# A change to a kernel

A Trainium2 kernel in raw Bass. Each change is traced through the code before it is run; then its result is given, and at the end why.

## The inputs

From the reference program:

~~~python
D_MODEL = 1024
BATCH = 1
SEQ = 512
DEPTH = 2
DEC_BATCH = 8
DEC_SEQ = 4
PAST_LEN = 4096
PAGE_SIZE = 128
N_EVEN = (DEPTH + 1) // 2
N_ODD = DEPTH // 2
N_VMIX = max(N_ODD - 1, 0)
MIX_A = D_MODEL // 2
H_A = 4
DV_A = MIX_A // H_A
DK_A = DV_A // 2
KA_DIM = H_A * DK_A
GK_RANK = 16
GK_NORM = 16.0
MIX_B = D_MODEL - MIX_A
H_B = 4
DV_B = MIX_B // H_B
N_B = 128
KB_DIM = H_B * N_B
SPLIT_SIZES = (KA_DIM, KA_DIM, MIX_A, MIX_A, GK_RANK, KB_DIM, KB_DIM, MIX_B, MIX_B)
IN_EVEN = sum(SPLIT_SIZES)
CHUNK = 64
LB_FLOOR = 1e-20
N_C = 64
H_C = D_MODEL // N_C
D_DECAY_LORA = 64
D_AAA_LORA = 64
D_MV_LORA = 32
D_GATE_LORA = 128
FFN_DIM = -(-8 * D_MODEL // (3 * 256)) * 256
PLE_DIM = 256
RMS_EPS = 1e-6
GN_EPS = 64e-5
kernel_name = 'gla_hgrn2_rwkv7_hybrid_step'
~~~

The reference program's inputs, by name, type and shape:

~~~text
x_prompt: float32 [1, 512, 1024]
x_sample: float32 [8, 4, 1024]
p_prompt: float32 [2, 1, 512, 256]
p_sample: float32 [2, 8, 4, 256]
state_gla: float32 [1, 8, 4, 64, 128]
state_hgrn: float32 [1, 8, 4, 128, 128]
state_rwkv: float32 [1, 8, 16, 64, 64]
state_shift: float32 [1, 8, 1024]
norm_mix: float32 [2, 1024]
norm_ffn: float32 [2, 1024]
norm_ple: float32 [2, 1024]
norm_final: float32 [1024]
w_in_even: float32 [1, 1024, 3600]
w_gk2: float32 [1, 16, 256]
b_gk: float32 [1, 256]
gla_norm: float32 [1, 128]
hgrn_gamma: float32 [1, 512]
hgrn_norm: float32 [1, 128]
w_out_even: float32 [1, 1024, 1024]
rw_mu: float32 [1, 6, 1024]
rw_wr: float32 [1, 1024, 1024]
rw_wk: float32 [1, 1024, 1024]
rw_wv: float32 [1, 1024, 1024]
rw_wo: float32 [1, 1024, 1024]
rw_w0: float32 [1, 1024]
rw_w1: float32 [1, 1024, 64]
rw_w2: float32 [1, 64, 1024]
rw_a0: float32 [1, 1024]
rw_a1: float32 [1, 1024, 64]
rw_a2: float32 [1, 64, 1024]
rw_v0: float32 [0, 1024]
rw_v1: float32 [0, 1024, 32]
rw_v2: float32 [0, 32, 1024]
rw_g1: float32 [1, 1024, 128]
rw_g2: float32 [1, 128, 1024]
rw_kk: float32 [1, 1024]
rw_ka: float32 [1, 1024]
rw_rk: float32 [1, 16, 64]
rw_lnw: float32 [1, 1024]
rw_lnb: float32 [1, 1024]
w_ffn_gate: float32 [2, 1024, 2816]
w_ffn_up: float32 [2, 1024, 2816]
w_ffn_down: float32 [2, 2816, 1024]
w_ple: float32 [2, 256, 1024]
w_ple_gate: float32 [2, 1024, 1024]
~~~

## The kernel

This version passes the check below. Parts that the changes do not touch are left out, as marked.

~~~python
from contextlib import ExitStack
import numpy as np
import concourse.bass as bass
from concourse import mybir
F32 = mybir.dt.float32
F32R = mybir.dt.float32r
ACT = mybir.ActivationFunctionType
ALU = mybir.AluOpType
ds = bass.ds
P = 128
D = 1024
KT = D // P
TP = 512
NB, ST = 8, 4
TS = NB * ST
T = TP + TS
TH = T // 2
FFN = 2816
FT = FFN // P // 2
PLE = 256
RMS_EPS = 1e-6
HA, DKA, HB, NBK, DV = 4, 64, 4, 128, 128
# ... lines 23 to 28 left out
HC, NC = 16, 64
CO = 32
CP = 64
NCP = TP // CP
LEVELSP = 6
GN_EPS = 64e-5
class Signal:
    def __init__(self, sem, name, seen, known):
        self.sem, self.name, self.seen, self.known, self.n = sem, name, seen, known, 0
    def done(self, step):
        self.n += 1
        assert (self.name, step) not in self.seen, (self.name, step)
        self.seen[self.name, step] = self.n
        return self.sem, 1
    def loaded(self, step):
        self.n += 16
        self.seen[self.name, step] = self.n
        return self.sem, 16
    def at(self, step):
        if self.known is not None:
            return self.sem, self.known[self.name, step]
        return self.sem, 1
# ... lines 51 to 53 left out
VCOL = {}
# ... lines 55 to 106 left out
def trunk(nc, a, o, known, seen, stop=99):
    ctx = ExitStack()
    with ctx:
# ... lines 110 to 122 left out
        xh = xs[:, 0:KT * T].rearrange("p (k t) -> p k t", k=KT)
        xl = xs[:, KT * T:2 * KT * T].rearrange("p (k t) -> p k t", k=KT)
        raw = sb("w_raw", [P, 2, FT * P])
# ... lines 126 to 138 left out
        ps = ctx.enter_context(nc.psum_tensor("ps", [P, 8, 512], F32))
        def col(name, i=0):
            half, at, _ = VCOL[name]
            return vec[:, half, at + i:at + i + 1]
        raw_in = [sem("slabA_loaded"), sem("slabB_loaded")]
        head_ok = [sem("slabA_head"), sem("slabB_head")]
        rest_ok = [sem("slabA_rest"), sem("slabB_rest")]
        mm_ok = [sem("productA"), sem("productB")]
        bank_free = [sem("banksA_read"), sem("banksB_read")]
        x_free = sem("input_tile_read")
        def W(name, layer):
            return a[name][layer]
        w_in = W("w_in_even", 0)
        stages = {}
        order = []
        def stage(name, n, units):
            stages[name] = (n, units)
            order.append(name)
        X = (xh, xl)
        for name, n in (("f_b", 2), ("gk", 1), ("k_a", 1), ("q_a", 1), ("q_b", 2), ("v_a", 2), ("i_b", 2), ("g_a", 2),
                        ("g_b", 2)):
            if name == "gk":
                stage("gk", 1, [(w_in, EVEN_IN["gk"], 0, 0, KT, X)])
                continue
            stage(name, n, [(w_in, EVEN_IN[name], 256, 0, KT, X), (w_in, EVEN_IN[name] + 128, 256, 0, KT, X)])
        stage("w_out", 4, [(W("w_out_even", 0), 0, 256, 0, KT, X), (W("w_out_even", 0), 128, 256, 0, KT, X)])
# ... lines 165 to 169 left out
        plew = nc.alloc_sbuf_tensor_at("ple_weight_split", [P, 2, PLE // P, D], F32R, offset=base + 4 * PLEW)
        plew_raw = nc.alloc_sbuf_tensor_at("ple_weight_raw", [P, PLE // P, D], F32, offset=base + 4 * 24000)
        def tail_stages(i):
            for half in range(2):
                c = half * FT * P
                stage(f"up{i}{half}", FT, [(W("w_ffn_gate", i), c, 128, 0, KT, X), (W("w_ffn_up", i), c, 128, 0, KT, X)])
                stage(f"down{i}{half}", 4, [(W("w_ffn_down", i), 0, 256, c, FT, (hid[:, 0], hid[:, 1])),
# ... lines 177 to 186 stand in the diff
        tail_stages(1)
        used = {}
        ab = [0, 0]
        for name in order:
            used[name] = tuple(ab)
            n, units = stages[name]
            for s in range(len(units)):
# ... lines 194 to 203 left out
        def sp_stage(sp, name, between=None):
            n, units = stages[name]
            def load(i):
                for s, (w, c, step, row, kt, _) in enumerate(units):
                    use = used[name][s] + i
                    if not (isinstance(use, int) and use == 0):
                        sp.wait_ge(rest_ok[s], use)
                    src = w[row:row + kt * P, :].rearrange("(k p) n -> p k n", p=P)
                    sp.dma_start(raw[:, s, 0:kt * P].rearrange("p (k n) -> p k n", k=kt),
                                 src[:, :, ds(i * step + c, P)]).then_inc(raw_in[s], 16)
# ... lines 214 to 221 left out
        def act_head(act, name, s, i):
            use, kt = used[name][s] + i, stages[name][1][s][4]
            act.wait_ge(raw_in[s], 16 * use + 16)
            act.wait_ge(mm_ok[s], use)
            act.activation(wh[:, s, 0:kt * P], raw[:, s, 0:kt * P], ACT.Copy).then_inc(head_ok[s], 1)
        def dve_rest(dve, name, s, i):
            use, kt = used[name][s] + i, stages[name][1][s][4]
            dve.wait_ge(head_ok[s], use + 1)
            dve.tensor_tensor(wl[:, s, 0:kt * P], raw[:, s, 0:kt * P], wh[:, s, 0:kt * P].bitcast(F32),
                              ALU.subtract).then_inc(rest_ok[s], 1)
        def ahead(split, eng, name, s, i, last):
            if not last:
                split(eng, name, s, i + 1)
                return
            at = order.index(name) + 1
            while at < len(order) and len(stages[order[at]][1]) <= s:
                at += 1
            if at < len(order):
                split(eng, order[at], s, 0)
        def token_halves(name):
            return (slice(0, TP // 2), slice(TP // 2, T)) if name == "rw_v" else (slice(0, TH), slice(TH, T))
        def unit_products(pe, name, i, s, ready=None, freed=False, between=None):
            _, _, _, _, kt, (uh, ul) = stages[name][1][s]
            use = used[name][s] + i
            pe.wait_ge(head_ok[s], use + 1)
            pe.wait_ge(rest_ok[s], use + 1)
            pe.wait_ge(bank_free[s], use)
            for k in range(kt):
                if ready is not None:
                    ready(pe, k)
                for w, x, first in ((wh, uh, True), (wh, ul, False), (wl, uh, False)):
                    for h, half in enumerate(token_halves(name)):
                        mm = pe.matmul(ps[:, 2 * s + h, 0:half.stop - half.start], w[:, s, k * P:(k + 1) * P],
                                       x[:, k, half], start=first and k == 0, stop=k == kt - 1 and w is wl)
                if freed and k < kt - 1:
                    mm.then_inc(x_free, 1)
# ... lines 258 to 263 stand in the diff
                for s in range(len(units)):
                    unit_products(pe, name, i, s, freed=freed and last and s == len(units) - 1)
            first = 0
            if ready is not None:
                for s in range(len(units)):
                    unit_products(pe, name, 0, s, ready if s == 0 else None, freed and n == 1,
                                  between if s == 0 else None)
                first = 1
            each(pe, n, name, products, first)
        def out2(s):
            return ps[:, 2 * s:2 * s + 2, 0:TH]
        def two(ap):
            return ap.rearrange("p (h t) -> p h t", h=2)
# ... lines 277 to 357 left out
        def act_embed(act):
# ... lines 359 to 368 left out
            for rows, at in pieces:
                act.activation(token_rs[rows, at], token_rs[rows, at], ACT.Ln, bias=eps[rows, 0:1],
                               scale=1.0 / D).then_inc(*E0.act.done(f"ln{at.start}"))
# ... lines 372 to 600 left out
        def pe_even_in(pe):
            for u, (name, i, s, last) in enumerate(even_units):
                between = (lambda: value_rows(pe, u - 1)) if u - 1 in value_tile else None
# ... lines 604 to 1032 left out
        def act_chunks(act):
# ... lines 1034 to 1071 left out
            act.activation(rstd_s, ps[:, 0, 8 * TS:16 * TS].rearrange("p (h t) -> p h t", h=8), ACT.Ln, bias=eps_rms,
                           scale=1.0 / DV).then_inc(*E5.act.done("ms"))
            for first in (0, 4):
                for h in range(first, first + 4):
                    act.wait_ge(*E5.pe.at(f"m{h}"))
                    act.activation(factor[:, h, :], ps[:, 3 + 4 * (h % 2), 0:TP], ACT.Ln, bias=eps_rms,
                                   scale=1.0 / DV).then_inc(*E5.act.done(f"m{h}"))
# ... lines 1079 to 1084 left out
        def dve_chunks(dve):
            for c in range(NCE):
                for kt in range(KTILES):
                    src = ps[:, kv_bank(c, kt), (kt % 4) * DV:(kt % 4 + 1) * DV]
# ... lines 1089 to 1257 left out
        def tail_of(i):
            S = Section(f"ple_in{i}")
            last = [(bank_free[s], used[f"up{i}0"][s]) for s in range(2)]
# ... lines 1261 to 1347 left out
            tiles = [(j, j // 2, j % 2) for j in range(8)]
            def pe_ple(pe):
                for j, it, s in tiles:
                    unit_products(pe, name, it, s, tile_ready(norm_p) if j == 0 else None,
                                  between=(lambda: pe_mean(pe, norm_p)) if j == 0 else None)
# ... lines 1353 to 1402 left out
        F = Section("final")
# ... lines 1404 to 1416 left out
        def act_final(act):
            gained(act, KT - 1)
            act.wait_ge(*F.pe.at("mean"))
            for rows, at in ((slice(0, P), slice(0, 4)), (slice(0, TS), slice(4, 5))):
                act.activation(norm_y.rs[rows, at], ps[rows, 7, at], ACT.Ln, bias=eps[rows, 0:1],
                               scale=1.0 / D).then_inc(*F.act.done(f"ln{at.start}"))
# ... lines 1423 to 1489 left out
        DECAY = float(np.exp(-0.5))
        O0 = Section("odd_mix")
        O1 = Section("odd_proj")
# ... lines 1493 to 1495 left out
        a_of = lambda t: tiles_k[:, t, 0:T]
        r_of = lambda t: tiles_k[:, t, T:2 * T]
        rows_p = tiles_k[:, :, 0:2 * TP]
        keys_p = lambda t, b: tiles_k[:, t, 0:2 * TP].rearrange("p (n s t) -> p n s t", n=NCP, s=2)[:, :, b ^ t % 2, :]
        keys_s = lambda t, b: tiles_k[:, t, 2 * TP + b * TS:2 * TP + (b + 1) * TS]
        qrF = mix[:, 8704:17408].rearrange("p (i s t) -> p i s t", i=KT, s=2)
        by64 = lambda ap: ap.rearrange("p (n t) -> p n t", t=CP)
        dx = cols(17408, KT, T)
# ... lines 1504 to 1506 left out
        xn = cols(21760, KT, T)
# ... lines 1508 to 1510 left out
        ymix = cols(SC0, 2, T)
        t1, t2, e1, e2 = (cols(SC0 + (2 + i) * T, T) for i in range(4))
        gs = cols(SC0 + 6 * T, T)
        omka = mix[:, SC0 + 7 * T:SC0 + 7 * T + KT]
# ... lines 1515 to 1519 left out
        wc = raw[:, :, D + TH:D + TH + 96].rearrange("p s (i n) -> p s i n", i=4)
        down_x, down_dx = ([r_of(at + k // 4)[:, k % 4 * P:(k % 4 + 1) * P] for k in range(KT)] for at in (6, 4))
        low2 = [nc.alloc_sbuf_tensor_at(f"odd_low_rank_{k}", [P, 3 * P], F32, offset=at + 4 * (D + FT * P * slot))
# ... lines 1523 to 1527 left out
        s16 = tab[0:HC, 0:T]
# ... lines 1529 to 1532 left out
        hsel = tab[:, 928:1056].rearrange("p (k h) -> p k h", k=KT)
        batO = tab[:, 1056:1064]
        lvP = odd_levels[:, :].rearrange("p (l t) -> p l t", l=LEVELSP)
        def pool_low(pool):
            for i in range(2):
                pool.wait_ge(mm_ok[i], used["ple0"][i])
            pool.dma_start(tab[:, 0:1064], a["odd_tables"]).then_inc(*O0.dma.loaded("tab"))
            pool.dma_start(odd_levels[:, :], a["odd_levels"]).then_inc(*O0.dma.loaded("levels"))
            for m, name in enumerate(("rw_w1", "rw_a1")):
                for k in (0, 4):
                    at = r_of(6 + k // 4)[:, 0:4 * P].rearrange("p (k n) -> p k n", k=4)
                    pool.dma_start(at[:, :, 64 * m:64 * m + 64], a[name][0][k * P:(k + 4) * P, :].rearrange(
                        "(k p) n -> p k n", p=P)).then_inc(*O0.dma.loaded(f"{name}{k}"))
            for k in range(3):
                at = slice(3 * P * k, min(3 * P * (k + 1), D))
                for r, name in ((slice(0, 64), "rw_w2"), (slice(64, P), "rw_a2")):
                    pool.dma_start(low2[k][r, 0:at.stop - at.start], a[name][0][:, at]).then_inc(
                        *O0.dma.loaded("all" if k == 2 and name == "rw_a2" else f"{name}{k}"))
            pool.wait_ge(*O0.dma.at("all"))
            for k in range(KT):
                for m, at in ((0, 1), (1, 4)):
                    side = slice(64 * m, 64 * m + 64)
                    pool.tensor_scalar(down_dx[k][:, side], down_x[k][:, side], col("rw_mu", 8 * at + k), None,
                                       ALU.mult).then_inc(*O0.pool.done(f"down{k}{m}"))
        low_tiles = {2: ((2, 0), (4, 1), (6, 2)), 3: ((1, 3), (3, 4), (5, 5)), 4: ((1, 6), (4, 7))}
        t_of = lambda i: (t1, t2, e1, e2)[i % 4]
        def pe_r(pe):
            for s in range(2):
                pe.wait_ge(head_ok[s], used["rw_r"][s] + 1)
                pe.wait_ge(rest_ok[s], used["rw_r"][s] + 1)
                pe.wait_ge(bank_free[s], used["rw_r"][s])
            pe.wait_ge(*O0.dma.at("all"))
            pe.wait_ge(*O0.pool.at(f"down{KT - 1}1"))
            for q in range(KT + 4):
                if q < KT:
                    pe.wait_ge(*O0.dve.at(f"dx{q}"))
                    for w, x in ((down_x, xn), (down_dx, dx)):
                        for h in range(2):
                            mm = pe.matmul(ps[:, 4 + h, 0:TH], w[q], x[:, q, h * TH:(h + 1) * TH],
                                           start=q == 0 and w is down_x, stop=q == KT - 1 and w is down_dx)
                    if q == KT - 1:
                        mm.then_inc(*O0.pe.done("low"))
                if 1 <= q < KT + 1:
                    pe.wait_ge(*O1.dve.at(f"rw_rl{q - 1}"))
                for s, k in ((0, q - 1), (1, q - 4)):
                    if 0 <= k < KT:
# ... lines 1579 to 1586 stand in the diff
                for h, tokens in enumerate(token_halves(name)):
                    mm = pe.matmul(ps[:, 2 * s + h, 0:tokens.stop - tokens.start], w[:, s, k * P:(k + 1) * P], x[:, k, tokens],
                                   start=first and k == 0, stop=k == kt - 1 and w is wl)
            return mm
        def low_rank(u):
            def up(pe, k):
                for at, i in low_tiles.get(u, ()):
                    if at == k:
                        if i == 0:
                            pe.wait_ge(*O0.act.at("la"))
                            pe.wait_ge(*O0.dve.at("omka"))
                            pe.transpose(ps[0:72, 7, 0:P], shT[:, 0:72], ident[:, :]).then_inc(*O0.pe.done("shift"))
                        for b, r, name in ((4, slice(0, 64), "w2"), (6, slice(64, P), "a2")):
                            if i > 0:
                                pe.wait_ge(*O0.act.at(f"{name[0]}{i - 1}"))
                            elif name == "a2":
                                pe.wait_ge(*O0.dve.at("shift"))
                            for h in range(2):
                                mm = pe.matmul(ps[:, b + h, 0:TH], low2[i // 3][r, i % 3 * P:(i % 3 + 1) * P],
                                               low[r, h * TH:(h + 1) * TH], start=True, stop=True)
                            mm.then_inc(*O0.pe.done(f"{name}{i}"))
            return up
        def act_r(act):
            x_head(act, "rw_r")
            for u in range(KT):
# ... lines 1612 to 1614 left out
                act.wait_ge(mm_ok[s], used["rw_r"][s] + i + 1)
# ... lines 1616 to 1618 left out
                act.activation(two(r_of(u)), out2(s), ACT.Copy).then_inc(bank_free[s], 1)
                if u == 0:
                    act.wait_ge(*O0.pe.at("low"))
                    act.activation(two(low[0:64, :]), ps[0:64, 4:6, 0:TH], ACT.Tanh).then_inc(*O0.act.done("lw"))
                    act.activation(two(low[64:P, :]), ps[64:P, 4:6, 0:TH], ACT.Copy).then_inc(*O0.act.done("la"))
                for _, k in low_tiles.get(u + 1, ()):
                    act.wait_ge(*O0.pe.at(f"w2{k}"))
                    if k >= 4:
                        act.wait_ge(*O1.dve.at(f"mid{k - 4}"))
                    act.activation(two(t_of(k)), ps[:, 4:6, 0:TH], ACT.Sigmoid, bias=col("rw_w0", k)).then_inc(
                        *O0.act.done(f"w{k}"))
                    act.wait_ge(*O0.pe.at(f"a2{k}"))
                    act.activation(two(a_of(k)), ps[:, 6:8, 0:TH], ACT.Sigmoid, bias=col("rw_a0", k)).then_inc(
                        *O0.act.done(f"a{k}"))
        def x_head(act, name):
            for k in range(KT):
                act.wait_ge(*O1.dve.at(f"{name}y{k}"))
                act.activation(two(xh[:, k, :]), slots_of(name)[k % 3], ACT.Copy).then_inc(*O1.act.done(f"{name}h{k}"))
# ... lines 1637 to 1639 left out
        def shifted(dve, k):
            dve.wait_ge(*norm_o.s.dve.at(f"y{k}"))
            last = vec[:, 1, VCOL["state_shift"][1]:VCOL["state_shift"][1] + 64].rearrange("p (b k) -> p k b", k=KT)
# ... lines 1643 to 1647 left out
            dve.tensor_tensor(d4[:, :, 0], last[:, k, :], x4[:, :, 0], ALU.subtract).then_inc(*O0.dve.done(f"dx{k}"))
        def dve_r(dve):
            dve.wait_ge(*norm_o.s.act.at("rstd"))
            normal(dve, 0)
            for k in range(KT):
# ... lines 1653 to 1657 left out
                dve.wait_ge(*O0.dve.at(f"dx{k}"))
                mixed(dve, "rw_r", k)
            x_rest(dve, "rw_r", KT - 1)
            for u in range(KT):
# ... lines 1662 to 1664 left out
                dve.wait_ge(mm_ok[s], used["rw_r"][s] + i + 1)
                ahead(dve_rest, dve, "rw_r", s, i, u >= KT - 2)
                if u == 0:
# ... lines 1668 to 1670 left out
                    dve.tensor_scalar(omka, vec[:, 1, VCOL["rw_ka"][1]:VCOL["rw_ka"][1] + KT], -1.0, 1.0, ALU.mult,
                                      ALU.add).then_inc(*O0.dve.done("omka"))
                if u == 1:
                    dve.wait_ge(*O0.pe.at("shift"))
                    dve.tensor_copy(lioS, ps[0:72, 7, 0:P]).then_inc(*O0.dve.done("shift"))
                for _, k in low_tiles.get(u, ()):
                    decay_sums(dve, k)
        def decay_sums(dve, k):
            dve.wait_ge(*O0.act.at(f"w{k}"))
            dve.tensor_tensor_scan(qrF[:, k, 1, :], resetO, t_of(k), 0.0, ALU.mult, ALU.add).then_inc(*O0.dve.done(f"b{k}"))
            dve.wait_ge(*O0.dve.at(f"b{k}"))
            dve.tensor_tensor(qrF[:, k, 0, :], qrF[:, k, 1, :], t_of(k), ALU.subtract)
            first = qrF[:, k, :, 0:TP].rearrange("p s (n h t) -> p s n h t", h=2, t=CO)[:, :, :, 0, :]
            middle = wc[:, k // 4, k % 4, 0:NCP]
            dve.tensor_copy(middle, first[:, 1, :, CO - 1]).then_inc(*O1.dve.done(f"half{k}"))
            dve.wait_ge(*O1.dve.at(f"half{k}"))
            dve.tensor_tensor(first, first, middle.unsqueeze(1).unsqueeze(3).to_broadcast([P, 2, NCP, CO]),
                              ALU.subtract).then_inc(*O1.dve.done(f"mid{k}"))
        lioS = r_of(KT - 1)[0:72, 0:P]
        def pool_shift(pool):
            pool.wait_ge(*O0.dve.at("shift"))
            pool.dma_start(o["shift_prompt"].rearrange("i b (k c) -> (i b k) c", c=P), lioS[0:KT, :]).then_inc(out_sem, 16)
# ... lines 1693 to 1699 stand in the diff
            if k >= 3:
                dve.wait_ge(*O1.dve.at(f"{name}l{k - 3}"))
            elif name != seq[0]:
                dve.wait_ge(*O1.dve.at(f"{seq[seq.index(name) - 1]}l{KT - 1}"))
            dve.scalar_tensor_tensor(out=slots_of(name)[k % 3], in0=two(dx[:, k, :]),
                                     scalar=col("rw_mu", 8 * mixes[name] + k), in1=two(xn[:, k, :]), op0=ALU.mult,
                                     op1=ALU.add).then_inc(*O1.dve.done(f"{name}y{k}"))
        def dve_x(dve, name):
            for k in range(3):
                mixed(dve, name, k)
            for k in range(KT):
                x_rest(dve, name, k)
                if k + 3 < KT:
                    mixed(dve, name, k + 3)
        def x_rest(dve, name, k):
            dve.wait_ge(*O1.act.at(f"{name}h{k}"))
# ... lines 1716 to 1730 stand in the diff
            return ready
        def units_of(name):
            n, units = stages[name]
            return [(i, s, len(units) * i + s, i == n - 1) for i in range(n) for s in range(len(units))]
        def plain(eng_split, name):
            def run(eng):
                for i, s, t, last in units_of(name):
# ... lines 1738 to 1801 stand in the diff
            pe.matmul(ps[:, 4 + t % 3, :], spread_n[:, t * P:(t + 1) * P], n16[:, 0:TP], start=True, stop=True).then_inc(
                *O1.pe.done(f"sp{t}"))
        def pool_spread(pool):
            pool.wait_ge(*O1.dve.at(f"end{KT - 1}"))
            pool.wait_ge(*O1.act.at(f"k0{KT - 1}"))
# ... lines 1807 to 1870 stand in the diff
                ahead(dve_rest, dve, "rw_v", s, i, last)
                if t == 0:
                    dve.wait_ge(*O1.dve.at(f"rw_vl{KT - 1}"))
                dve.tensor_copy(v_of(t).rearrange("p (h k) t -> p h k t", h=2), ps[:, 2 * s:2 * s + 2, 0:TP // 2].rearrange(
                    "p h (k t) -> p h k t", k=4))
                dve.tensor_copy(v_sample[:, t, :], ps[:, 2 * s + 1, TP // 2:T - TP // 2]).then_inc(bank_free[s], 1)
                if t >= 2:
# ... lines 1878 to 1882 left out
            dve.tensor_tensor(qrF[:, :, 0, TP:T], qrF[:, :, 0, TP:T], tails, ALU.mult)
            ends = tiles_k[:, :, 2 * TP + TS:2 * TP + 2 * TS]
            dve.tensor_tensor(ends, ends, tails, ALU.mult).then_inc(*O1.dve.done("nrm"))
        def normed(dve, t):
            dve.wait_ge(*O1.pe.at(f"sp{t}"))
            dve.tensor_tensor(qrF[:, t, 0, 0:TP], qrF[:, t, 0, 0:TP], ps[:, 4 + t % 3, :], ALU.mult)
            dve.tensor_tensor(keys_p(t, 1), keys_p(t, 1), by64(ps[:, 4 + t % 3, :]), ALU.mult).then_inc(*O1.dve.done(f"nm{t}"))
        odd_parts = [
# ... lines 1891 to 1897 stand in the diff
        tile_heads = [(i, p, c) for i in range(KT // 2) for p in range(2) for c in range(2)]
        places = [(i, p, g) for i in range(4) for p in range(2) for g in range(2)]
        places2 = [(i, p) for i in range(4) for p in range(2)]
        id32 = mix[:, SC0 + 3072:SC0 + 3072 + CO]
        id64 = mix[:, SC0 + 3104:SC0 + 3104 + CP]
        g2, spread = quad[:, 0:D], quad[0:HC, D:2 * D]
        free = mix[:, 21760:24320]
# ... lines 1905 to 2056 left out
        def act_stream(act, m):
            par = m % 2
            for kind, x in parts_of(m):
# ... lines 2060 to 2065 left out
                if "act" in readers(m, kind, x):
                    act.wait_ge(*O2.pe.at(name))
                    if kind == "st":
                        dst, src = hs[:, :, :, x, :], ps[:, bank_of(m, 0), :].rearrange("p (i b v) -> p i b v", i=4, b=2)
                    elif m == SAMPLE and kind == "P":
                        dst, src = pps[0][:, 0:P], ps[:, bank_of(m, 0), 0:P]
                    elif m == SAMPLE and kind == "vt":
                        dst, src = vu_sample, ps[:, bank_of(m, 0), :].rearrange("p (i g v) -> p i g v", i=4, g=2)
                    elif m == SAMPLE:
                        dst, src = kb_sample.rearrange("p i b c -> p i (b c)"), ps[:, bank_of(m, 0), :].rearrange(
                            "p (i c) -> p i c", i=KT // 2)
                    elif kind == "vt":
                        dst, src = values_in(m, 0)
                    elif kind == "kt":
                        dst = rows_p[:, :, P * m:P * m + P].rearrange("p (b t) x -> p b t x", b=2)
                        src = both(m, 512).rearrange("p b (t x) -> p b t x", t=4)
                    else:
                        dst = (aTs if kind == "aT" else pps)[par].rearrange("p (c x) -> p c x", c=2)
                        src = both(m, 256)
# ... lines 2085 to 2094 left out
        def scores_to(eng, p):
            for g in range(2):
                r = 64 * p + 32 * g
                dst = aTs[0][r:r + 32, 0:P].rearrange("p (n t) -> p n t", t=CO)
                src = sc_sample[64 * p + 32:64 * p + 64, g, :, 0:CO]
# ... lines 2100 to 2124 left out
        def dve_stream(dve, m):
# ... lines 2126 to 2134 left out
            for kind, x in parts_of(m):
# ... lines 2136 to 2141 left out
                if "dve" in readers(m, kind, x):
# ... lines 2143 to 2182 left out
                    else:
                        dst, src = values_in(m, 1)
# ... lines 2185 to 2290 left out
        def act_chunk(act, n, go_on):
# ... lines 2292 to 2300 left out
            src = ps[half(0) if n < SAMPLE else slice(32, 64), 2:4, 256:512].rearrange("p g (i v) -> p g i v", i=4)
# ... lines 2302 to 2310 left out
        def dve_chunk(dve, n, go_on):
# ... lines 2312 to 2315 left out
            src = ps[half(1) if n < SAMPLE else slice(96, 128), 2:4, 256:512].rearrange("p g (i v) -> p g i v", i=4)
# ... lines 2317 to 2346 left out
        def pe_state_rows(pe, b):
# ... lines 2348 to 2351 left out
            for i in range(KT):
                src = hs[:, i // 2, i % 2, b, :] if b < NB else hst[:, i, :]
# ... lines 2354 to 2652 left out
    for _ in range(2):
# ... lines 2654 to 2667 left out
~~~

## The check

Each version is built for the chip and then run in the instruction-level simulator with its race detector on. The run must end, and the outputs must be finite and agree with the reference within bounds. A version can fail by a data race, a semaphore race, a deadlock, NaN or inf, wrong values, a read of memory that it has not written, or a refusal by the build. The simulator fills memory that was never written with NaN and refuses most reads of bytes that still belong to an earlier tile.

## Change 1, to the kernel above

~~~diff
--- before.py
+++ after.py
@@ -177,10 +177,7 @@
                                             (W("w_ffn_down", i), 128, 256, c, FT, (hid[:, 0], hid[:, 1]))])
             stage(f"ple{i}", 4, [(W("w_ple_gate", i), 0, 256, 0, KT, X), (W("w_ple_gate", i), 128, 256, 0, KT, X)])
         tail_stages(0)
-        for name in ("r", "k", "g1", "v"):
-            if name == "g1":
-                stage("rw_g1", 1, [(W("rw_g1", 0), 0, 0, 0, KT, X)])
-                continue
+        for name in ("r", "k", "v"):
             w = W(f"rw_w{name}", 0)
             stage(f"rw_{name}", 4, [(w, 0, 256, 0, KT, X), (w, 128, 256, 0, KT, X)])
         stage("rw_o", 4, [(W("rw_wo", 0), 0, 256, 0, KT, X), (W("rw_wo", 0), 128, 256, 0, KT, X)])
@@ -258,6 +255,22 @@
                 if between is not None and k == kt // 2:
                     between()
             mm.then_inc(mm_ok[s], 1)
+        PAIR_LAG = 4
+        def last_pair(pe, name, between):
+            n = stages[name][0]
+            for q in range(KT + PAIR_LAG):
+                for s, k in ((0, q), (1, q - PAIR_LAG)):
+                    if k == 0:
+                        pe.wait_ge(head_ok[s], used[name][s] + n)
+                        pe.wait_ge(rest_ok[s], used[name][s] + n)
+                        pe.wait_ge(bank_free[s], used[name][s] + n - 1)
+                    if 0 <= k < KT:
+                        mm = tile_products(pe, name, s, k)
+                        if k == KT - 1:
+                            mm.then_inc(mm_ok[s], 1)
+                        elif s == 1:
+                            mm.then_inc(x_free, 1)
+                between(q)
         def pe_stage(pe, name, ready=None, freed=False, between=None):
             n, units = stages[name]
             def products(i, last):
@@ -1579,8 +1592,9 @@
                         mm = tile_products(pe, "rw_r", s, k)
                         if k == KT - 1:
                             mm.then_inc(mm_ok[s], 1)
-            for u in range(2, KT):
-                unit_products(pe, "rw_r", u // 2, u % 2, low_rank(u), u == KT - 1)
+            for u in range(2, KT - 2):
+                unit_products(pe, "rw_r", u // 2, u % 2, low_rank(u))
+            last_pair(pe, "rw_r", lambda q: None)
         def tile_products(pe, name, s, k):
             _, _, _, _, kt, (uh, ul) = stages[name][1][s]
             for w, x, first in ((wh, uh, True), (wh, ul, False), (wl, uh, False)):
@@ -1693,7 +1707,7 @@
             pool.dma_start(o["shift_sample"].rearrange("i b (k c) -> (i b k) c", c=P), lioS[KT:72, :]).then_inc(
                 out_sem, 16)
         mixes = {"rw_r": 0, "rw_k": 2, "rw_g1": 5, "rw_v": 3}
-        seq = ["rw_r", "rw_k", "rw_g1", "rw_v"]
+        seq = ["rw_r", "rw_k", "rw_v"]
         def slots_of(name):
             return two(ymix[:, 1, :]), raw[:, :, D:D + TH], two(ymix[:, 0, :]) if seq.index(name) < 2 else two(resetO)
         def mixed(dve, name, k):
@@ -1716,15 +1730,16 @@
             dve.tensor_tensor(two(xl[:, k, :]), slots_of(name)[k % 3], two(xh[:, k, :].bitcast(F32)),
                               ALU.subtract).then_inc(*O1.dve.done(f"{name}l{k}"))
         def act_x(act, name):
-            at = seq.index(name)
             for k in range(KT):
-                if k < KT - 1:
-                    act.wait_ge(x_free, (KT - 1) * (at - 1) + k + 1)
-                else:
-                    for s in range(2):
-                        act.wait_ge(mm_ok[s], used[name][s])
-                act.wait_ge(*O1.dve.at(f"{name}y{k}"))
-                act.activation(two(xh[:, k, :]), slots_of(name)[k % 3], ACT.Copy).then_inc(*O1.act.done(f"{name}h{k}"))
+                act_x_tile(act, name, k)
+        def act_x_tile(act, name, k):
+            if k < KT - 1:
+                act.wait_ge(x_free, (KT - 1) * (seq.index(name) - 1) + k + 1)
+            else:
+                for s in range(2):
+                    act.wait_ge(mm_ok[s], used[name][s])
+            act.wait_ge(*(v_mixed_by(k) if name == "rw_v" else O1.dve).at(f"{name}y{k}"))
+            act.activation(two(xh[:, k, :]), slots_of(name)[k % 3], ACT.Copy).then_inc(*O1.act.done(f"{name}h{k}"))
         def x_ready(name):
             def ready(pe, k):
                 pe.wait_ge(*O1.dve.at(f"{name}l{k}"))
@@ -1738,64 +1753,133 @@
                     eng.wait_ge(mm_ok[s], used[name][s] + i + 1)
                     ahead(eng_split, eng, name, s, i, last)
             return run
+        late_bufs = [xn[:, k, :] for k in range(3)]
+        def bufs(t):
+            return (e1, t1, t2) if t < KT - 1 else late_bufs
+        def v_mixed_by(k):
+            return O1.pool
+        def key_factor(act, t):
+            if t == KT - 1:
+                act.wait_ge(*O1.dve.at(f"rw_vl{KT - 1}"))
+            act.activation(bufs(t)[2], a_of(t), ACT.Identity, scale=col("rw_ka", t), bias=omka[:, t:t + 1]).then_inc(
+                *O1.act.done(f"f{t}"))
+        def key_squares(act, t, s):
+            sq, raw_k, _ = bufs(t)
+            if 0 < t < KT - 1:
+                act.wait_ge(*O1.pe.at(f"nn{t - 1}"))
+            act.activation(two(sq), out2(s), ACT.Square, scale=col("rw_kk", t)).then_inc(*O1.act.done(f"sq{t}"))
+            if 0 < t < KT - 1:
+                act.wait_ge(*O1.dve.at(f"end{t - 1}"))
+            act.activation(two(raw_k), out2(s), ACT.Copy, scale=col("rw_kk", t)).then_inc(*O1.act.done(f"k{t}"))
+        def key_decays(act, t):
+            act.wait_ge(*O1.dve.at(f"mid{t if t else KT - 1}"))
+            if t == 0:
+                act.activation(wc[:, :, :, 0:NCP], wc[:, :, :, 0:NCP], ACT.Exp, scale=-DECAY).then_inc(*O1.act.done("halves"))
+            if t > 0:
+                act.wait_ge(*O1.dve.at(f"end{t - 1}"))
+            act.activation(e2, qrF[:, t, 1, :], ACT.Exp, scale=DECAY).then_inc(*O1.act.done(f"e2{t}"))
+            act.activation(qrF[:, t, 1, :], qrF[:, t, 1, :], ACT.Exp, scale=-DECAY)
+            act.activation(qrF[:, t, 0, :], qrF[:, t, 0, :], ACT.Exp, scale=-DECAY).then_inc(*O1.act.done(f"e{t}"))
+        def keys_out(act, t):
+            scaled_k = bufs(t)[2]
+            act.wait_ge(*O1.dve.at(f"be{t}"))
+            act.activation(keys_p(t, 0), by64(scaled_k[:, 0:TP]), ACT.Copy)
+            act.activation(keys_s(t, 0), scaled_k[:, TP:T], ACT.Copy).then_inc(*O1.act.done(f"k0{t}"))
         def act_k(act):
-            for i, s, t, last in units_of("rw_k"):
-                if t == KT - 1:
-                    act_x(act, "rw_g1")
+            key_factor(act, 0)
+            for i, s, t, last in units_of("rw_k")[:KT - 2]:
                 act.wait_ge(mm_ok[s], used["rw_k"][s] + i + 1)
                 ahead(act_head, act, "rw_k", s, i, last)
-                if t == KT - 1:
-                    act_g1(act)
-                    act_x(act, "rw_v")
-                if t > 0:
-                    act.wait_ge(*O1.pe.at(f"nn{t - 1}"))
-                act.activation(two(e1), out2(s), ACT.Square, scale=col("rw_kk", t)).then_inc(*O1.act.done(f"sq{t}"))
-                if t > 0:
-                    act.wait_ge(*O1.dve.at(f"end{t - 1}"))
-                act.activation(two(t1), out2(s), ACT.Copy, scale=col("rw_kk", t)).then_inc(*O1.act.done(f"k{t}"))
-                act.wait_ge(*O1.dve.at(f"mid{t if t else KT - 1}"))
-                if t == 0:
-                    act.activation(wc[:, :, :, 0:NCP], wc[:, :, :, 0:NCP], ACT.Exp, scale=-DECAY).then_inc(*O1.act.done("halves"))
-                act.activation(e2, qrF[:, t, 1, :], ACT.Exp, scale=DECAY).then_inc(*O1.act.done(f"e2{t}"))
-                act.activation(qrF[:, t, 1, :], qrF[:, t, 1, :], ACT.Exp, scale=-DECAY)
-                act.activation(qrF[:, t, 0, :], qrF[:, t, 0, :], ACT.Exp, scale=-DECAY).then_inc(*O1.act.done(f"e{t}"))
-                act.wait_ge(*O1.dve.at(f"be{t}"))
-                act.activation(keys_p(t, 0), by64(t2[:, 0:TP]), ACT.Copy)
-                act.activation(keys_s(t, 0), t2[:, TP:T], ACT.Copy).then_inc(*O1.act.done(f"k0{t}"))
+                key_squares(act, t, s)
+                key_decays(act, t)
+                keys_out(act, t)
+                key_factor(act, t + 1)
+            for k in range(4):
+                act_x_tile(act, "rw_v", k)
+            act.wait_ge(mm_ok[0], used["rw_k"][0] + 4)
+            ahead(act_head, act, "rw_k", 0, 3, True)
+            for k in range(4, KT):
+                act_x_tile(act, "rw_v", k)
+            key_squares(act, KT - 2, 0)
+            act.wait_ge(mm_ok[1], used["rw_k"][1] + 4)
+            ahead(act_head, act, "rw_k", 1, 3, True)
+            key_factor(act, KT - 1)
+            key_squares(act, KT - 1, 1)
+            key_decays(act, KT - 2)
+            keys_out(act, KT - 2)
+            key_decays(act, KT - 1)
+            keys_out(act, KT - 1)
+            act.wait_ge(*O1.pe.at(f"g1{KT - 1}"))
+            act.activation(two(gs), ps[:, 6:8, 0:TH], ACT.Sigmoid).then_inc(*O1.act.done("gs"))
         def act_v(act):
             for i, s, t, last in units_of("rw_v"):
                 act.wait_ge(mm_ok[s], used["rw_v"][s] + i + 1)
                 ahead(act_head, act, "rw_v", s, i, last)
-                if t == 1:
+                if t == 2:
                     act.wait_ge(*O1.dve.at("n16"))
                     act.activation(n16, n16, ACT.Ln, scale=float(2.0 ** 17)).then_inc(*O1.act.done("ln"))
                     act.wait_ge(*O1.act.at("ln"))
                     act.activation(n16, n16, ACT.Exp, scale=-0.5, bias=bias17[0:HC]).then_inc(*O1.act.done("rs"))
+        g1_after = {0: (0,), 1: (1, 2), 2: (3,), 3: (4, 5), 4: (6,), 5: (7,)}
         def pe_k(pe):
-            for i, s, t, last in units_of("rw_k"):
-                unit_products(pe, "rw_k", i, s, x_ready("rw_k") if t == 0 else None, t == KT - 1)
+            for i, s, t, last in units_of("rw_k")[:KT - 2]:
+                unit_products(pe, "rw_k", i, s, x_ready("rw_k") if t == 0 else None)
                 if t == 0:
                     pe.wait_ge(*O0.act.at(f"a{KT - 1}"))
                 else:
                     k_sums(pe, t - 1)
-            pe_stage(pe, "rw_g1", x_ready("rw_g1"), freed=True)
+                for j in g1_after[t]:
+                    gate_products(pe, j)
+            last_pair(pe, "rw_k", lambda q: k_sums(pe, KT - 3) if q == 6 else None)
             unit_products(pe, "rw_v", 0, 0, x_ready("rw_v"))
+            k_sums(pe, KT - 2)
+            unit_products(pe, "rw_v", 0, 1)
             k_sums(pe, KT - 1)
-            for i, s, t, last in units_of("rw_v")[1:]:
+            for i, s, t, last in units_of("rw_v")[2:]:
                 unit_products(pe, "rw_v", i, s)
-                if t >= 2:
-                    spread_norm(pe, t - 2)
-            for t in range(KT - 2, KT):
-                spread_norm(pe, t)
+                for j in spread_after.get(t, ()):
+                    spread_norm(pe, j)
             for t in range(KT):
                 mm = pe.matmul(ps[:, 7, t * TS:(t + 1) * TS], spread_n[:, t * P:(t + 1) * P], n16[:, TP:T],
                                start=t == 0, stop=t == KT - 1, skip_group_check=True)
             mm.then_inc(*O1.pe.done("sps"))
+        spread_after = {3: (0,), 4: (1, 2), 5: (3, 4), 6: (5, 6), 7: (7,)}
+        gate_slots = two(ymix[:, 1, :]), raw[:, :, D:D + TH]
+        def gate_products(pe, j):
+            pe.wait_ge(*O1.dma.at(f"g1{j // 3}"))
+            pe.wait_ge(*O1.pool.at(f"gy{j}"))
+            for h in range(2):
+                mm = pe.matmul(ps[:, 6 + h, 0:TH], low2[j // 3][:, j % 3 * P:(j % 3 + 1) * P], gate_slots[j % 2][:, h, :],
+                               start=j == 0, stop=j == KT - 1)
+            mm.then_inc(*O1.pe.done(f"g1{j}"))
+        def mixed_on_pool(pool, slot, mu, k, done):
+            pool.scalar_tensor_tensor(out=slot, in0=two(dx[:, k, :]), scalar=col("rw_mu", 8 * mu + k), in1=two(xn[:, k, :]),
+                                      op0=ALU.mult, op1=ALU.add).then_inc(*O1.pool.done(done))
+        def pool_k(pool):
+            pool.wait_ge(*O0.pe.at(f"a2{KT - 1}"))
+            for j in range(3):
+                n = min(3, KT - 3 * j)
+                pool.dma_start(low2[j][:, 0:n * P].rearrange("p (k n) -> p k n", k=n),
+                               a["rw_g1"][0][3 * j * P:(3 * j + n) * P, :].rearrange("(k p) n -> p k n", p=P)).then_inc(
+                    *O1.dma.loaded(f"g1{j}"))
+            pool.wait_ge(*O1.dve.at(f"rw_kl{KT - 1}"))
+            for j in range(KT):
+                if j >= 2:
+                    pool.wait_ge(*O1.pe.at(f"g1{j - 2}"))
+                mixed_on_pool(pool, gate_slots[j % 2], mixes["rw_g1"], j, f"gy{j}")
+            for k in range(KT):
+                if k < 3:
+                    pool.wait_ge(*O1.pe.at(f"g1{KT - 1}"))
+                else:
+                    pool.wait_ge(*O1.dve.at(f"rw_vl{k - 3}"))
+                mixed_on_pool(pool, slots_of("rw_v")[k % 3], mixes["rw_v"], k, f"rw_vy{k}")
         n16 = e1[0:HC, :]
         spread_n = mix[0:HC, SC0 + 2 * T:SC0 + 2 * T + D]
         def spread_norm(pe, t):
             if t == 0:
                 pe.wait_ge(*O1.act.at("rs"))
+                pe.wait_ge(*O1.dve.at("s16"))
+                pe.wait_ge(*O1.act.at("gs"))
                 pe.wait_ge(*O1.dma.at("spread"))
             if t >= 3:
                 pe.wait_ge(*O1.dve.at(f"nm{t - 3}"))
@@ -1807,64 +1891,69 @@
             pool.dma_start(spread_n, a["key_spread"]).then_inc(*O1.dma.loaded("spread"))
         def k_sums(pe, t):
             pe.wait_ge(*O1.act.at(f"sq{t}"))
-            for h in range(2):
-                mm = pe.matmul(ps[0:HC, 4 + h, 0:TH], hsel[:, t, :], e1[:, h * TH:(h + 1) * TH], start=t == 0,
+            pe.wait_ge(*O1.dve.at(f"s{t}"))
+            for j, (src, h) in enumerate(((bufs(t)[0], 0), (bufs(t)[0], 1), (t2s, 0), (t2s, 1))):
+                mm = pe.matmul(ps[32 * j:32 * j + HC, 4, 0:TH], hsel[:, t, :], src[:, h * TH:(h + 1) * TH], start=t == 0,
                                stop=t == KT - 1)
             mm.then_inc(*O1.pe.done(f"nn{t}"))
-            pe.wait_ge(*O1.dve.at(f"s{t}"))
-            for h in range(2):
-                mm = pe.matmul(ps[0:HC, 6 + h, 0:TH], hsel[:, t, :], t2s[:, h * TH:(h + 1) * TH], start=t == 0,
-                               stop=t == KT - 1)
-            mm.then_inc(*O1.pe.done(f"s{t}"))
         t2s = ymix[:, 0, :]
+        def key_product(dve, s, t):
+            _, _, scaled_k = bufs(t)
+            dve.wait_ge(*O1.act.at(f"f{t}"))
+            dve.wait_ge(*O1.act.at(f"k{t}"))
+            dve.tensor_tensor(two(scaled_k), two(scaled_k), out2(s), ALU.mult).then_inc(*O1.dve.done(f"kp{t}"))
+            dve.wait_ge(*O1.dve.at(f"kp{t}"))
+            dve.sem_inc(bank_free[s], 1)
+        def key_tile(dve, t):
+            _, raw_k, scaled_k = bufs(t)
+            if t > 0:
+                dve.wait_ge(*O1.pe.at(f"nn{t - 1}"))
+            dve.scalar_tensor_tensor(out=t2s, in0=scaled_k, scalar=col("rw_rk", t), in1=r_of(t), op0=ALU.mult,
+                                     op1=ALU.mult).then_inc(*O1.dve.done(f"s{t}"))
+            dve.wait_ge(*O1.act.at(f"e{t}"))
+            grown = qrF[:, t, 1, :]
+            dve.tensor_copy(wc[:, t // 4, t % 4, 8:16], by64(grown[:, 0:TP])[:, :, CP - 1])
+            dve.tensor_copy(wc[:, t // 4, t % 4, 16:24], grown[:, TP:T].rearrange("p (b t) -> p b t", t=ST)[:, :, ST - 1]
+                            ).then_inc(*O1.dve.done(f"wc{t}"))
+            dve.wait_ge(*O1.dve.at(f"s{t}"))
+            dve.tensor_tensor(scaled_k, scaled_k, e2, ALU.mult).then_inc(*O1.dve.done(f"k0{t}"))
+            dve.wait_ge(*O1.dve.at(f"wc{t}"))
+            dve.tensor_tensor(grown, r_of(t), grown, ALU.mult)
+            dve.wait_ge(*O1.dve.at(f"k0{t}"))
+            dve.tensor_tensor(e2, a_of(t), e2, ALU.mult).then_inc(*O1.dve.done(f"be{t}"))
+            dve.tensor_tensor(qrF[:, t, 0, :], raw_k, qrF[:, t, 0, :], ALU.mult)
+            dve.wait_ge(*O1.dve.at(f"be{t}"))
+            dve.tensor_tensor(keys_p(t, 1), by64(raw_k[:, 0:TP]), by64(e2[:, 0:TP]), ALU.mult)
+            dve.tensor_tensor(keys_s(t, 1), raw_k[:, TP:T], e2[:, TP:T], ALU.mult).then_inc(*O1.dve.done(f"end{t}"))
+        def v_tiles(dve, tiles):
+            for k in tiles:
+                x_rest(dve, "rw_v", k)
         def dve_k(dve):
-            for i, s, t, last in units_of("rw_k"):
-                if t == KT - 1:
-                    dve_x(dve, "rw_g1")
+            for i, s, t, last in units_of("rw_k")[:KT - 2]:
                 dve.wait_ge(mm_ok[s], used["rw_k"][s] + i + 1)
                 ahead(dve_rest, dve, "rw_k", s, i, last)
-                if t == KT - 1:
-                    plain(dve_rest, "rw_g1")(dve)
-                    dve_x(dve, "rw_v")
-                if t > 0:
-                    dve.wait_ge(*O1.act.at(f"k0{t - 1}"))
-                dve.tensor_scalar(t2, a_of(t), col("rw_ka", t), omka[:, t:t + 1], ALU.mult,
-                                  ALU.add).then_inc(*O1.dve.done(f"f{t}"))
-                dve.wait_ge(*O1.dve.at(f"f{t}"))
-                dve.wait_ge(*O1.act.at(f"k{t}"))
-                dve.tensor_tensor(two(t2), two(t2), out2(s), ALU.mult).then_inc(*O1.dve.done(f"kp{t}"))
-                dve.wait_ge(*O1.dve.at(f"kp{t}"))
-                dve.sem_inc(bank_free[s], 1)
-                if t > 0:
-                    dve.wait_ge(*O1.pe.at(f"s{t - 1}"))
-                dve.scalar_tensor_tensor(out=t2s, in0=t2, scalar=col("rw_rk", t), in1=r_of(t), op0=ALU.mult,
-                                         op1=ALU.mult).then_inc(*O1.dve.done(f"s{t}"))
-                dve.wait_ge(*O1.act.at(f"e{t}"))
-                grown = qrF[:, t, 1, :]
-                dve.tensor_copy(wc[:, t // 4, t % 4, 8:16], by64(grown[:, 0:TP])[:, :, CP - 1])
-                dve.tensor_copy(wc[:, t // 4, t % 4, 16:24], grown[:, TP:T].rearrange("p (b t) -> p b t", t=ST)[:, :, ST - 1]
-                                ).then_inc(*O1.dve.done(f"wc{t}"))
-                dve.wait_ge(*O1.dve.at(f"s{t}"))
-                dve.tensor_tensor(t2, t2, e2, ALU.mult).then_inc(*O1.dve.done(f"k0{t}"))
-                dve.wait_ge(*O1.dve.at(f"wc{t}"))
-                dve.tensor_tensor(grown, r_of(t), grown, ALU.mult)
-                dve.wait_ge(*O1.dve.at(f"k0{t}"))
-                dve.tensor_tensor(e2, a_of(t), e2, ALU.mult).then_inc(*O1.dve.done(f"be{t}"))
-                dve.tensor_tensor(qrF[:, t, 0, :], t1, qrF[:, t, 0, :], ALU.mult)
-                dve.wait_ge(*O1.dve.at(f"be{t}"))
-                dve.tensor_tensor(keys_p(t, 1), by64(t1[:, 0:TP]), by64(e2[:, 0:TP]), ALU.mult)
-                dve.tensor_tensor(keys_s(t, 1), t1[:, TP:T], e2[:, TP:T], ALU.mult).then_inc(*O1.dve.done(f"end{t}"))
+                key_product(dve, s, t)
+                key_tile(dve, t)
+            v_tiles(dve, range(4))
+            dve.wait_ge(mm_ok[0], used["rw_k"][0] + 4)
+            ahead(dve_rest, dve, "rw_k", 0, 3, True)
+            v_tiles(dve, range(4, KT))
+            key_product(dve, 0, KT - 2)
+            dve.wait_ge(mm_ok[1], used["rw_k"][1] + 4)
+            ahead(dve_rest, dve, "rw_k", 1, 3, True)
+            key_product(dve, 1, KT - 1)
+            key_tile(dve, KT - 2)
+            key_tile(dve, KT - 1)
             dve.wait_ge(*O1.act.at("halves"))
             later = wc[:, :, :, NCP:2 * NCP - 1]
             dve.tensor_tensor(later, later, wc[:, :, :, 1:NCP], ALU.mult).then_inc(*O1.dve.done("decays"))
-            dve.wait_ge(*O1.pe.at(f"s{KT - 1}"))
-            dve.tensor_scalar(two(n16), ps[0:HC, 4:6, 0:TH], 1e-24, None, ALU.max).then_inc(*O1.dve.done("n16"))
-            dve.tensor_copy(two(s16), ps[0:HC, 6:8, 0:TH]).then_inc(*O1.dve.done("s16"))
-        def act_g1(act):
-            for i, s, t, last in units_of("rw_g1"):
-                act.wait_ge(mm_ok[s], used["rw_g1"][s] + i + 1)
-                ahead(act_head, act, "rw_g1", s, i, last)
-                act.activation(two(gs), out2(s), ACT.Sigmoid).then_inc(bank_free[s], 1)
+            dve.wait_ge(*O1.pe.at(f"nn{KT - 1}"))
+            for h in range(2):
+                mm = dve.tensor_scalar(n16[:, h * TH:(h + 1) * TH], ps[32 * h:32 * h + HC, 4, 0:TH], 1e-24, None, ALU.max)
+            mm.then_inc(*O1.dve.done("n16"))
+            for h in range(2):
+                mm = dve.tensor_copy(s16[:, h * TH:(h + 1) * TH], ps[64 + 32 * h:64 + 32 * h + HC, 4, 0:TH])
+            mm.then_inc(*O1.dve.done("s16"))
         def dve_v(dve):
             for i, s, t, last in units_of("rw_v"):
                 dve.wait_ge(mm_ok[s], used["rw_v"][s] + i + 1)
@@ -1891,7 +1980,7 @@
             dict(gpsimd=pool_low),
             dict(tensor=lambda e: pe_norm(e, norm_o), scalar=lambda e: act_norm(e, norm_o)),
             dict(tensor=pe_r, scalar=act_r, vector=dve_r, gpsimd=pool_shift),
-            dict(tensor=pe_k, scalar=act_k, vector=dve_k),
+            dict(tensor=pe_k, scalar=act_k, vector=dve_k, gpsimd=pool_k),
             dict(scalar=act_v, vector=dve_v, gpsimd=pool_spread),
         ]
         SAMPLE = NCP
~~~

### Trace

1. Hunks in order.
- Stage list: `rw_g1` leaves the slab stages. Order becomes rw_r, rw_k, rw_v, rw_o.
- `last_pair`: new lagged loop on banks 0-3, `mm_ok`, `x_free`.
- `pe_r`: units 2..5, then `last_pair`.
- `seq` loses rw_g1. `act_x` is split by tile, and rw_v waits on `O1.pool`.
- Key path: `late_bufs` in xn, `key_factor` on ACT, `gate_products` on banks 6-7, `pool_k` with three DMAs into low2 and Pool mixing.
- `k_sums`: four groups in bank 4 at partitions 0, 32, 64, 96. The DVE side is split into `key_product` and `key_tile`, and `act_g1` is removed.
- Section table: `pool_k` is added before `pool_spread`.

2. `last_pair`, q = 0..11. At q=0, s=0 waits for heads and rests at used+4 and `bank_free[0]` at used+3. At q=4, s=1 waits for the same counts. Those heads come from `ahead` at units 4 and 5, and the frees from reading units 4 and 5. At q=7, s=0 posts `mm_ok[0]`; at q=11, s=1 posts `mm_ok[1]`. Each mm carries at most one increment.

3. Does `x_free` release a tile too early? It fires on s=1, tile k, at q=k+4, and s=0 read that tile at q=k. MATMULs complete in program order by the Trainium skill's TensorE page. rw_r and rw_k post 7 each; rw_k waits for k+1 and rw_v for 7+k+1. Tile 7 waits for both `mm_ok` counts. The counts fit.

4. Low-rank units sit at u=2,3,4, inside range(2, 6), so none is lost.

5. Buffers for t<7 are e1, t1, t2. `key_factor(0)` writes t2 with no wait of its own. t2 was last read by `decay_sums(5)` at DVE u=3. The ACT call that makes the rw_k heads stands in left-out lines, but `act_x_tile` waits `rw_ky{k}`, and those DVE steps follow the sums if the call sits where `x_ready("rw_k")` needs it. Later, `key_factor(t+1)` follows `be{t}`, after DVE's last touch of t2.

6. t=7 uses xn tiles 0..2. Can Pool still be reading xn? `key_factor(7)` waits `rw_vl7`, which follows `h7` and so `vy7`; Pool has then finished. Squares and raw_k follow on the same ACT. Whether another writer uses the xn bytes before `k07` is in left-out lines.

7. `k_sums` at t=0..7 starts each bank-4 group once, at t=0, in its own quadrant. The Trainium skill's PSUM page makes the zero region bank × quadrant, so starts at 32, 64 and 96 do not clear earlier groups. DVE reads partitions 0 and 32 for norms, 64 and 96 for s16, matching j=0..3. Both reads wait `nn7`.

8. Middle trip t=3: PE unit 3, then `k_sums(2)` waits sq2 and s2, then gates 4 and 5. ACT waits nn2 before e1; DVE waits nn2 before t2s. No cycle appears.
Last trips: nn5 is posted at q=6, letting ACT reach sq6 and DVE reach s6. DVE runs product 6, product 7, tile 6, tile 7. ACT runs k6, f7, k7, e6, `k06`, then e7. rw_v unit 0 needs kp6, and `k_sums(6)` then provides nn6 for s7. This closes without a circle.

9. rw_v mixing: `vy0..2` wait `g17`, posted after unit 5; `vy3` waits `rw_vl0`. DVE reaches `v_tiles` after tile 5. ACT handles tiles 0..3 first, then the head that rest_ok[0] needs. The tiles progress.

10. Spreads: sp0 follows unit 3, after ACT's work at t=2. sp1 and sp2 follow unit 4; sp3 waits nm0 and sp7 waits nm4. `normed(t-2)` is fed in time if the left-out call keeps that argument. Bank 4 is guarded by `rs` and `s16`, and banks 6 and 7 by `gs`.

11. Is PSUM 6-7 free for gate 0? `O0.act.at("a7")` is waited after unit 0. ACT reads the finished gate only after `g17`. The slots ymix 1 and raw columns 1024..1295 are free after `rw_kl7`, and reuse waits `g1{j-2}`. Operands of Pool's `scalar_tensor_tensor` are all SBUF; the Trainium skill does not say whether Pool lacks this form.

12. low2 reload: the wait `O0.pe.at("a27")` follows every w2 and a2 read. Tiles carry 3, 3 and 2 blocks of 128 columns, within 384. The space is safe.

13. What proves that each load landed? `pool_k` issues j=0,1,2 back to back:
`.then_inc(*O1.dma.loaded(f"g1{j}"))`.
All three add 16 to one semaphore, with no wait between them. If no left-out load precedes them, recorded values are 16, 32, 48. PE executes
`pe.wait_ge(*O1.dma.at(f"g1{j // 3}"))`: 16 for gates 0..2, 32 for 3..5, 48 for 6 and 7.

14. Could the value 16 belong to a different load? A DMA's completion consists of +1s from up to 16 engines, and the Trainium skill's DMA page says that two DMAs in flight sharing one semaphore can satisfy a lower multiple before the earlier has landed. Increments of g11 and g12 can fill the count while part of low2[0] is outstanding. The same holds at 32. An earlier load on the semaphore would shift the numbers, not order the three.

15. Does another wait rescue it? Gate 0 also waits `gy0`, a Pool compute increment. Pool gets there through `rw_kl7` and never waits on `O1.dma`, so `gy0` says nothing about DMA completion. Issuing from one queue gives no completion order either. In contrast, `pool_low` has printed waits only on "all", the final total of its many loads. Only the g12 wait at 48 has that property.

16. Weighing: the slab schedule, bank sharing and late buffers hold in the printed lines. The one unclosed place is the partial waits for g10 and g11, reached first at gate 0. By values the loads have a long head start, so a plain run would probably be numerically right, yet the waits can be met by different increments on every schedule. The remaining doubt is whether the detector treats same-queue loads as ordered. The forecast is a semaphore race on `O1.dma` at PE.

Verdict before the run: it fails with a semaphore race (chance of passing: 43 in 100).

### Result

The version was refused by the build.

~~~text
ValueError: I-17727: Engine Pool is invalid for TensorScalarPtr instruction. Must be DVE. A scalar_tensor_tensor runs only on the Vector engine (DVE), and the compiler refuses the program. Use nc.vector.scalar_tensor_tensor
  line 2721, in trunk: @block.gpsimd
  line 2725, in _: part["gpsimd"](pool)
  line 1869, in pool_k: mixed_on_pool(pool, gate_slots[j % 2], mixes["rw_g1"], j, f"gy{j}")
  line 1856, in mixed_on_pool: pool.scalar_tensor_tensor(out=slot, in0=two(dx[:, k, :]), scalar=col("rw_mu", 8 * mu + k), in1=two(xn[:, k, :]),
~~~

## Trying a fix

The build says that scalar_tensor_tensor (TensorScalarPtr) runs only on DVE. The change's mixed_on_pool issues it on gpsimd; the trace of calls ends at the first gate tile, gy0, and the rw_vy tiles use the same helper. A repair can give Pool instructions that it accepts. pool_low already uses pool.tensor_scalar with a col operand, so the slot can receive dx times mu, then add xn after a wait on the first step. This keeps the mixing on Pool and the final signals gy and rw_vy. The refusal stands before a second fault from steps 13 to 15: g10, g11 and g12 are in flight on O1.dma together, while gate_products waits at partial totals. Waiting for g12 counts all three loads.

~~~diff
--- before.py
+++ after.py
@@ -1847,5 +1847,5 @@
         gate_slots = two(ymix[:, 1, :]), raw[:, :, D:D + TH]
         def gate_products(pe, j):
-            pe.wait_ge(*O1.dma.at(f"g1{j // 3}"))
+            pe.wait_ge(*O1.dma.at("g12"))
             pe.wait_ge(*O1.pool.at(f"gy{j}"))
             for h in range(2):
@@ -1854,6 +1854,8 @@
             mm.then_inc(*O1.pe.done(f"g1{j}"))
         def mixed_on_pool(pool, slot, mu, k, done):
-            pool.scalar_tensor_tensor(out=slot, in0=two(dx[:, k, :]), scalar=col("rw_mu", 8 * mu + k), in1=two(xn[:, k, :]),
-                                      op0=ALU.mult, op1=ALU.add).then_inc(*O1.pool.done(done))
+            pool.tensor_scalar(slot, two(dx[:, k, :]), col("rw_mu", 8 * mu + k), None,
+                               ALU.mult).then_inc(*O1.pool.done(f"{done}m"))
+            pool.wait_ge(*O1.pool.at(f"{done}m"))
+            pool.tensor_tensor(slot, slot, two(xn[:, k, :]), ALU.add).then_inc(*O1.pool.done(done))
         def pool_k(pool):
             pool.wait_ge(*O0.pe.at(f"a2{KT - 1}"))
~~~

Both Pool forms are ordinary ones, and the intermediate wait orders the read of the slot after its write. The extra step names are unique, and readers wait only for the final add. All three low2 loads are issued without waiting for PE's gates, so the full-count wait adds no circle. The risks are an unseen load on O1.dma, the four groups in bank 4, and left-out uses of xn or the slots. Chance of passing: 70 in 100.

The patched version failed with a data race.

~~~text
RaceCondition: Single-core race (core 0)
WRITE(mix) without proper synchronization with prior op READ(mix) which is Activation instruction #442, but this WRITE is only synchronized with Activation instructions through #441.
Prior Instruction I-13794 : ACT Activation wait:S[odd_proj_dve]>=53 out=[dt.float32@mix_set:[[30016, 128], [128, 8], [1, 64]]] in=[dt.float32@mix_set+27744:[[30016, 128], [1, 512]], 0, 1, 0] func=ActivationFunctionType.Copy 
Current Instruction I-13796 : ACT Activation out=[dt.float32@mix_set+27744:[[30016, 128], [1, 544]]] in=[dt.float32@mix_set+1088:[[30016, 128], [1, 544]], dt.float32@mix_set+29921:[[30016, 128], [1, 1]], dt.float32@vectors_set+137:[[256, 128], [1, 1]], 0] func=ActivationFunctionType.Identity  update:S[odd_proj_act]++1
~~~

### A second try, on top of the first

The build now accepts the Pool steps, so the refusal is gone and a data race that it hid shows. The write I-13796 is key_factor for tile 1: its input starts at 1088, which is one tile of T + T columns in tiles_k, and its bias at 29921 is omka column 1. It writes 544 columns of t2 at 27744. The prior read I-13794 takes 512 of them in keys_out(act, 0), whose first activation carries no increment. The next one posts k00, but ACT starts key_factor(act, 1) with no wait on it. Before the change DVE wrote the factor after a wait on k0 of the previous tile; moving it to ACT dropped that wait. The repair restores it in the loop, where every refill of t2 follows keys_out. The last factor writes xn tile 2 instead.

~~~diff
--- before.py
+++ after.py
@@ -1794,4 +1794,5 @@
                 key_decays(act, t)
                 keys_out(act, t)
+                act.wait_ge(*O1.act.at(f"k0{t}"))
                 key_factor(act, t + 1)
             for k in range(4):
~~~

The second activation of keys_out posts k0 after the first on the same in-order engine, so the wait covers both reads of t2 for tiles 0 to 5. It asks only for an increment already issued by ACT, so it cannot deadlock. Later refills go to xn after rw_vl7. The remaining risk is another unordered access further on: the late buffers, the four quadrants of bank 4, or a left-out user of these bytes. Chance of passing: 66 in 100.

The patched version passed the check.

The run confirms that all the patches together satisfy the check; it was not run on a chip. The `k0{t}` wait cures the reported race: the next factor is written only after both reads in `keys_out` are complete. Placing it inside `key_factor` for tiles 1 to 6 would do as well. The `g12` wait was never tested alone and keeps gates 0 to 5 from starting on partly loaded weights.

## Why change 1 failed

The first message states the rule that decides this version: the instruction form itself is tied to the Vector engine, so no wait, buffer or count matters. Before the change the same mixing stood only in `mixed`, on `dve`, where the form is allowed.

The second run shows a further rule: within ACT, issue order alone did not satisfy the race detector for this overwrite. The second factor may be written only after a wait that covers the reads in `keys_out`, or an explicit drain on ACT after them. The nearest wait there, on `be{t}`, reaches back to ACT work before those reads. The run shows what the detector asks for; it does not show that a chip would overwrite the bytes before they are read.

The partial waits on `g10` and `g11` are a third matter, which no run reported. The increments of a later load are ordered neither after PE's wait nor after the increments that it counts. Waiting for the total of the three leaves no uncounted load among them.

On a chip. The build refuses this version, so no program exists and nothing reaches a chip.

On a chip. The build refuses this version, so no program exists and nothing reaches a chip.

The trace in hindsight. Step 11 had the deciding instruction in hand and left its legality on Pool open; step 16 then dropped that doubt from the weighing. Every printed `scalar_tensor_tensor` before the change is on `dve`, while `pool_low` scales its weights with `pool.tensor_scalar`; that contrast marked the form as untested on Pool. A build refusal also comes before any race.

Step 5 says that "`key_factor(t+1)` follows `be{t}`, after DVE's last touch of t2". The nearer neighbour is `keys_out`, where ACT itself reads `scaled_k` just before `key_factor` overwrites it. The second run reported exactly that pair, so the step asked about the wrong engine. Step 16 is therefore false where it calls the partial waits the one unclosed place: the form on Pool and this overwrite of t2 were open as well.

Steps 13 and 14 name the partial waits on `g10` and `g11`. The patched version waits for `g12` instead. No run shows whether that place alone would have failed here.

To carry over. When a change moves work to another engine, check each instruction form against that engine before any ordering, then look for the waits that the move dropped; a `scalar_tensor_tensor` moved from the Vector engine to Pool is refused by the build.
